# A change to a kernel

A Trainium2 kernel in Tile. Each change is traced through the code before it is run; then its result is given, and at the end why.

## The inputs

From the reference program:

~~~python
D_MODEL = 1024
BATCH = 1
SEQ = 2048
DEPTH = 1
CHUNK = 64
Q_BLOCK = 128
N_MIXERS = 2
EPS = 1e-6
NEG_INF = -1e30
N_MEM = 256
MEM_HEADS = 4
MEM_HEAD_DIM = 64
MEM_WIDTH = MEM_HEADS * MEM_HEAD_DIM
POOL_WINDOWS = (2, 4, 8, 16)
POOL_GROUPS = len(POOL_WINDOWS)
POOL_GROUP_DIM = 192
POOL_WIDTH = POOL_GROUPS * POOL_GROUP_DIM
MLA_HEADS = 6
QK_NOPE = 128
QK_ROPE = 64
V_HEAD = 128
Q_LORA = 384
KV_LORA = 256
MLA_WIDTH = MLA_HEADS * V_HEAD
ROPE_THETA = 10000.0
MIX_WIDTH = POOL_WIDTH + MEM_WIDTH
POOL_IN = POOL_WIDTH + MEM_WIDTH + MIX_WIDTH
MLA_IN = Q_LORA + KV_LORA + QK_ROPE + MEM_WIDTH + MIX_WIDTH
N_POOL_LAYERS = (DEPTH + N_MIXERS - 1) // N_MIXERS
N_MLA_LAYERS = DEPTH // N_MIXERS
kernel_name = "hybrid_pool_mla_memory_trunk"
_drawn_inputs = setup_inputs
def setup_inputs(seed: int = 0) -> dict:
    key = jax.random.key(seed)
    ks = jax.random.split(key, 20)
    f32 = jnp.float32
    def nrm(k, shape, fan_in):
        return jax.random.normal(k, shape, f32) * (fan_in ** -0.5)
    def gain(k, shape):
        return 1.0 + 0.02 * jax.random.normal(k, shape, f32)
    x = jax.random.normal(ks[0], (BATCH, SEQ, D_MODEL), f32)
    mem = jax.random.normal(ks[1], (BATCH, N_MEM, D_MODEL), f32)
    start = jax.random.randint(ks[2], (BATCH, 1), 0, 4096, dtype=jnp.int32)
    positions = (start + jnp.arange(SEQ, dtype=jnp.int32)[None, :]).astype(jnp.int32)
    return {
        "x": x,
        "mem": mem,
        "positions": positions,
        "norm_g": gain(ks[3], (DEPTH, D_MODEL)),
        "mem_norm_g": gain(ks[4], (D_MODEL,)),
        "w_mem_kv": nrm(ks[5], (DEPTH, D_MODEL, 2 * MEM_WIDTH), D_MODEL),
        "w_out": nrm(ks[6], (DEPTH, MIX_WIDTH, D_MODEL), MIX_WIDTH),
        "pool_w_in": nrm(ks[7], (N_POOL_LAYERS, D_MODEL, POOL_IN), D_MODEL),
        "pool_w_group": nrm(ks[8], (N_POOL_LAYERS, POOL_GROUPS, POOL_GROUP_DIM, POOL_GROUP_DIM), POOL_GROUP_DIM),
        "pool_scale": gain(ks[9], (N_POOL_LAYERS, POOL_WIDTH)),
        "mla_w_in": nrm(ks[10], (N_MLA_LAYERS, D_MODEL, MLA_IN), D_MODEL),
        "mla_q_norm_g": gain(ks[11], (N_MLA_LAYERS, Q_LORA)),
        "mla_w_uq": nrm(ks[12], (N_MLA_LAYERS, Q_LORA, MLA_HEADS * (QK_NOPE + QK_ROPE)), Q_LORA),
        "mla_kv_norm_g": gain(ks[13], (N_MLA_LAYERS, KV_LORA)),
        "mla_w_ukv": nrm(ks[14], (N_MLA_LAYERS, KV_LORA, MLA_HEADS * (QK_NOPE + V_HEAD)), KV_LORA),
        "final_norm_g": gain(ks[15], (D_MODEL,)),
    }
def setup_inputs(seed=0):
    import zlib
    import numpy as np
    out = dict(_drawn_inputs(seed))
    spreads = {}
    factors = {'norm_g': 5.063, 'mem_norm_g': 27.433, 'pool_scale': 21.235, 'final_norm_g': 8.17}
    for name, (base, spread) in spreads.items():
        noise = np.random.default_rng([zlib.crc32(name.encode()), seed]).standard_normal(out[name].shape)
        drawn = base * np.exp(spread * noise) if base else spread * noise
        out[name] = __import__('jax').numpy.asarray(drawn.astype(out[name].dtype))
    for name, factor in factors.items():
        out[name] = (out[name] * factor).astype(out[name].dtype)
    return out
~~~

## The kernel

This version passes the check below. Parts that the changes do not touch are left out, as marked.

~~~python
from contextlib import ExitStack
import concourse.bass as bass
import concourse.tile as tile
from concourse import mybir
from concourse.masks import make_identity
from concourse._compat import with_exitstack
F32 = mybir.dt.float32
F32R = mybir.dt.float32r
BF16 = mybir.dt.bfloat16
AF = mybir.ActivationFunctionType
ALU = mybir.AluOpType
AX = mybir.AxisListType
P = 128
D = 1024
S = 2048
KT = D // P
KH = KT // 2
BT = 512
NB = S // BT
QT = BT // P
NMEM = 256
GD = 192
NJ = 6
WINDOWS = (2, 4, 8, 16)
HALO = 16
EPS = 1e-6
N = HALO + BT
def _cast(nc, eng, hi, src):
    if eng == "pool":
        return nc.gpsimd.tensor_scalar(hi, src, 1.0, 1.0, ALU.mult, ALU.mult)
    if eng == "act":
        return nc.scalar.copy(hi, src)
    return nc.vector.tensor_copy(hi, src)
def _split(nc, hi, lo, src, hi_eng, lo_eng="dve"):
    _cast(nc, hi_eng, hi, src)
    e = nc.gpsimd if lo_eng == "pool" else nc.vector
    return e.tensor_tensor(out=lo, in0=src, in1=hi.bitcast(F32), op=ALU.subtract)
def _mm3(nc, ps, ahi, alo, bhi, blo, start, stop, **kw):
    nc.tensor.matmul(ps, lhsT=ahi, rhs=bhi, start=start, stop=False, **kw)
    nc.tensor.matmul(ps, lhsT=ahi, rhs=blo, start=False, stop=False, **kw)
    nc.tensor.matmul(ps, lhsT=alo, rhs=bhi, start=False, stop=stop, **kw)
@with_exitstack
def trunk(ctx, tc, x, xT, mem, memT, norm_g, mem_norm_g, w_mem, w_out, w_in, w_uT, w_g, p_scale, final_g,
          cinv, out):
    nc = tc.nc
    sp = nc.sync
# ... lines 47 to 53 stand in the diff
    up = pool("up", 2)
    sgp = pool("sgp", 2)
    att = pool("att", 2)
    small = pool("small", 4)
    ps_mm = pool("ps_mm", 4, space=bass.MemoryType.PSUM)
    ps_s = pool("ps_s", 2, space=bass.MemoryType.PSUM)
    ps_t = pool("ps_t", 2, space=bass.MemoryType.PSUM)
    dram = pool("dram", 1, space=bass.MemoryType.DRAM)
    def raw_tile(shape=(P, D)):
        return raw.tile(list(shape), F32, name="raw")
    def slot(n, shape=(P, KH, BT), dt=F32R):
        return sl.tile(list(shape), dt, name=f"x{n}")
    def zz(shape, dt=F32):
        n = 1
        for v in shape[1:]:
            n *= v
        t = zw.tile([P, HALO + D], dt, name="zz")[:, :n]
        if len(shape) == 3:
            t = t.rearrange("p (a b) -> p a b", a=shape[1])
        return t
    def long_tiles():
        return [att.tile([P, D], F32, name=n, **({} if n == "mq" else {"bufs": 1})) for n in ("mq", "mq", "pth", "ptl")]
    def sub(eng, o, a, b):
# ... lines 77 to 90 stand in the diff
    for g in range(0, 4, 2):
        load(out=wga[:, g:g + 2], in_=w_g[g:g + 2, 0:128, :].rearrange("g c e -> c g e"))
        load(out=wus[0][:, g:2 + 2 * g], in_=w_uT[0, :, g:2 + 2 * g])
    for l in range(2):
# ... lines 95 to 118 stand in the diff
    nc.scalar.dma_start(out=gm, in_=mem_norm_g)
    psc = const.tile([P, NJ], F32, name="psc")
    nc.scalar.dma_start(out=psc, in_=p_scale.rearrange("(j p) -> p j", p=P))
    ident = const.tile([P, P], F32, name="ident")
    make_identity(nc, ident)
    half = const.tile([P, QT], F32, name="half")
    nc.vector.memset(half, -0.5)
    halo = const.tile([P, NJ, HALO], F32, name="halo")
    nc.vector.memset(halo, 0.0)
    ci = const.tile([P, NJ, HALO], F32, name="ci")
    def rstd_of(ssq, n):
        v = small.tile([P, QT], F32, name="var")
        nc.vector.tensor_scalar(v[:, :n], ssq, 1.0 / D, EPS, ALU.mult, ALU.add)
        r = small.tile([P, QT], F32, name="rstd")
        nc.gpsimd.tensor_tensor(out=r[:, :n], in0=v[:, :n], in1=half[:, :n], op=ALU.pow)
        return r
    def rows_sq(src, t, acc):
        sp.dma_start(out=t, in_=src)
        nc.scalar.activation(out=t, in_=t, func=AF.Square, accum_out=acc)
# ... lines 138 to 222 stand in the diff
        X = x_slots((p,))[p]
        for k in range(0, KH, 2):
            rt = zz((P, 2, BT))
            sp.dma_start(out=rt, in_=xs_d[k:k + 2, :, AT[p], :].rearrange("k p t -> p k t"))
            for kk in range(2):
                _split(nc, X[0][:, k + kk, :], X[1][:, k + kk, :], rt[:, kk, :], "act")
        return X
    w_z = dram.tile([NJ, P, KT, P], F32, name="w_z")
    def fold():
        tails = [[pl.tile([P, 2, GD], F32R, name=n) for _ in range(2)] for pl, n in ((att, "pr"), (up, "u"))]
        for t in tails[0] + tails[1]:
            nc.vector.memset(t.bitcast(F32), 0.0)
        for l in range(2):
            r = slice(64 * l, 64 * l + 64)
            for a in range(2):
                _split(nc, tails[0][a][r, l, :], tails[1][a][r, l, :], wgb[r, a, :], "dve")
        for k in range(KT):
            zs = wus[k].rearrange("p g d -> p (g d)")
            ut = ch.tile([P, 2, 2, P], F32R, name=("wh", "wl")[k % 2])
            nc.scalar.copy(ut[:, 0], wus[k][:, 4:6, :])
            nc.gpsimd.tensor_tensor(out=ut[:, 1], in0=wus[k][:, 4:6, :], in1=ut[:, 0].bitcast(F32), op=ALU.subtract)
            pss = [ps_mm.tile([P, 2, GD], F32, name="mm") for _ in range(2)]
            for a, ps in enumerate(pss):
                for l in range(2):
                    nc.tensor.matmul(ps[:, l, :], lhsT=wus[k][:, 2 * a + l, :], rhs=wga[:, 2 * a + l, :], start=l == 0,
                                     stop=False)
                _mm3(nc, ps, ut[:, 0, a, :], ut[:, 1, a, :], tails[0][a], tails[1][a], False, True)
            for a, ps in enumerate(pss):
                c = slice(2 * a * GD, 2 * (a + 1) * GD)
# ... lines 252 to 258 stand in the diff
        ssm = small.tile([P, 2], F32, name="ssm", bufs=1)
        def long(name):
            return att.tile([P, D], F32, name=name, **({} if name == "mq" else {"bufs": 1}))
        mts = [long("mq").rearrange("p (k n) -> p k n", k=4) for _ in range(2)]
        wrs = [long(n) for n in ("pth", "ptl")]
        for c in range(2):
            sp.dma_start(out=mts[c], in_=memT[c])
        for c in range(2):
            sp.dma_start(out=wrs[c].rearrange("p (k n) -> p k n", k=2), in_=w_mem[c])
        for c in range(2):
            mt = mts[c]
            for kk in range(4):
                k = 4 * c + kk
                g = gm[:, k:k + 1]
                nc.scalar.mul(mh[c][:, kk, :], mt[:, kk, :], g)
                nc.vector.scalar_tensor_tensor(out=ml[c][:, kk, :], in0=mt[:, kk, :], scalar=g,
                                               in1=mh[c][:, kk, :].bitcast(F32), op0=ALU.mult, op1=ALU.subtract)
        pk = [pl.tile([P, NMEM], F32, name=n) for pl, n in ((ps_s, "sc"), (ps_t, "pt")) for _ in range(2)]
        for c in range(4):
            if c > 1:
                wrs.append(long("mq"))
                sp.dma_start(out=wrs[c].rearrange("p (k n) -> p k n", k=2), in_=w_mem[c])
            wr = wrs[c].rearrange("p (k n) -> p k n", k=2)
            for kk in range(2):
                k = 2 * c + kk
                hi, lo = chunk(wr[:, kk, :], "pool")
                xh, xl = mh[k // 4][:, k % 4, :], ml[k // 4][:, k % 4, :]
                for p in range(2):
                    w = slice(p * P, (p + 1) * P)
                    _mm3(nc, pk[p], hi[:, w], lo[:, w], xh, xl, k == 0, k == KT - 1)
                for t in range(2):
                    w = slice(t * P, (t + 1) * P)
                    _mm3(nc, pk[2 + t], xh[:, w], xl[:, w], hi[:, NMEM:], lo[:, NMEM:], k == 0, k == KT - 1)
        for t in range(2):
            rows_sq(mem[t * P:(t + 1) * P, :], long(("pth", "ptl")[t]), ssm[:, t:t + 1])
        rm = rstd_of(ssm, 2)
        rmb = up.tile([P, NMEM], F32, name="u")
        bcast_cols(rm, 2, rmb)
        nc.vector.tensor_scalar_mul(rmb, rmb, 0.125)
        for p in range(2):
            kf = att.tile([P, NMEM], F32, name="pr")
# ... lines 300 to 308 stand in the diff
            src = vf.rearrange("p (a h d) -> p a h d", a=2, h=2)
            for h in range(2):
                hi, lo = slice(64 * h, 64 * h + 64), slice(64 - 64 * h, 128 - 64 * h)
                _split(nc, vhl[:, t, :, h, hi], vhl[:, t, :, h, lo], src[:, :, h, :], "act")
    def chunk(src, hi_eng, shape=(P, BT), lo_eng="dve"):
        hi = ch.tile(list(shape), F32R, name="wh")
        lo = ch.tile(list(shape), F32R, name="wl")
        _split(nc, hi, lo, src, hi_eng, lo_eng)
        return hi, lo
    br_d = [dram.tile([NJ, P, 2, BT], F32, name=f"br_d{s}") for s in range(2)]
    g_d = [dram.tile([8, P, 2, BT], F32, name=f"g_d{s}") for s in range(2)]
    o_d = [dram.tile([2, P, 2, BT], F32, name=f"o_d{s}") for s in range(2)]
    q_d = [dram.tile([2, 2, P, 2, BT], F32, name=f"q_d{s}") for s in range(2)]
    def group(X, pair, take, between):
# ... lines 323 to 329 stand in the diff
        sub(g, s4, a12, s2)
# ... lines 331 to 337 stand in the diff
                     k == KH - 1, skip_group_check=onto is not None)
            between()
            return ps
        p1 = product(1)
        u2 = up.tile([P, BT], F32, name="u")
        nc.scalar.copy(u2, p1)
        p6 = product(6)
        add(nc.vector, u2, p6, u2)
        take(0, 0, product(2, 1), None)
        p5 = product(5)
        u4 = up.tile([P, BT], F32, name="u")
        add(nc.vector, u4, p5, u2)
        p7 = product(7)
# ... lines 351 to 358 stand in the diff
                add(nc.vector, src, ps, rest)
            q = zz((P, 2, BT), F32R)
            _split(nc, q[:, 0, :], q[:, 1, :], src, "act")
            for i in range(2):
                sp.dma_start(out=q_d[s][p, i, :, a, :], in_=q[:, i, :].bitcast(F32))
        return take
    def take_gate(s, j):
        def take(i, a, ps, rest):
            sg = sgp.tile([P, BT], F32, name="sg")
            if rest is not None:
                add(nc.vector, sg, ps, rest)
                ps = sg
            nc.scalar.activation(out=sg, in_=ps, func=AF.Silu)
            nc.scalar.dma_start(out=g_d[s][j + i, :, a, :], in_=sg)
# ... lines 373 to 379 stand in the diff
            if s == 0:
                nc.gpsimd.tensor_copy(halo[:, j, :], z[:, D:])
            gates = []
            for a in range(2):
                gates.append(sgp.tile([P, BT], F32, name="sg"))
                sp.dma_start(out=gates[a], in_=g_d[s][j, :, a, :])
            prev, off, sums = z, 0, {}
            for g in range(g1 + 1):
                step = 1 << g
# ... lines 389 to 396 stand in the diff
            for g, rr in ([(g0, slice(0, P))] if g0 == g1 else [(g0, slice(0, 64)), (g1, slice(64, P))]):
                if s == 0:
                    e = small.tile([P, HALO], F32, name="edge")
                    nc.vector.tensor_tensor(out=e[rr], in0=sums[g][rr, HALO:2 * HALO], in1=ci[rr, j, :], op=ALU.mult)
                nc.vector.scalar_tensor_tensor(out=yt[rr], in0=sums[g][rr, HALO:], scalar=1.0 / WINDOWS[g],
                                               in1=z[rr, HALO:], op0=ALU.mult, op1=ALU.subtract)
                if s == 0:
                    nc.vector.tensor_tensor(out=yt[rr, :HALO], in0=e[rr], in1=z[rr, HALO:2 * HALO], op=ALU.subtract)
            for a in range(2):
                v = yt[:, a * BT:(a + 1) * BT]
                nc.vector.scalar_tensor_tensor(out=v, in0=v, scalar=psc[:, j:j + 1], in1=gates[a], op0=ALU.mult,
                                               op1=ALU.mult)
            sp.dma_start(out=br_d[s][j], in_=yt.rearrange("p (a t) -> p a t", a=2))
# ... lines 410 to 415 stand in the diff
            else:
                add(nc.vector, v, ps, rest)
            left[i] -= 1
            if not left[i]:
                windows(j0 + i, zs[i])
        return take
    class Attention:
        def __init__(self, s):
            self.s = s
            self.probs, self.pts, self.mq = {}, {}, {}
            self.n = 0
        def where(self, i):
            ap, t = divmod(i, QT)
            return ap // 2, ap % 2, t
        def scores(self, i):
            a, p, t = self.where(i)
            if t == 0:
                mq = self.mq[a, p] = att.tile([P, 2, BT], F32R, name="mq")
                for h in range(2):
                    r, o = slice(64 * h, 64 * h + 64), slice(64 - 64 * h, 128 - 64 * h)
                    sp.dma_start(out=mq[r, h, :].bitcast(F32), in_=q_d[self.s][p, 0, r, a, :])
                    sp.dma_start(out=mq[o, h, :].bitcast(F32), in_=q_d[self.s][p, 1, r, a, :])
            mq = self.mq[a, p]
            ps = ps_s.tile([P, 2, NMEM], F32, name="sc")
# ... lines 440 to 446 stand in the diff
            su = small.tile([P, 2], F32, name="su")
            for h in range(2):
                nc.scalar.activation(out=pr[:, h, :], in_=ps[:, h, :], func=AF.Exp, bias=nm[:, h:h + 1],
                                     accum_out=su[:, h:h + 1])
            rc = small.tile([P, 2], F32, name="rc")
            nc.vector.reciprocal(rc, su)
            for h in range(2):
                nc.scalar.mul(pr[:, h, :], pr[:, h, :], rc[:, h:h + 1])
            self.probs[i] = pr
        def transposes(self, i):
            u, v = divmod(i, 2)
            if v == 0:
                self.pts[u] = tuple(att.tile([P, 4, NMEM], F32R, name=n, bufs=1) for n in ("pth", "ptl"))
            pr = self.probs.pop(i)
            ps = ps_t.tile([P, 4, P], F32, name="pt")
            for h in range(2):
                for kt in range(2):
                    nc.tensor.transpose(ps[:, 2 * h + kt, :], pr[:, h, kt * P:(kt + 1) * P], ident)
            c = slice(v * P, (v + 1) * P)
            _split(nc, self.pts[u][0][:, :, c], self.pts[u][1][:, :, c], ps, "act")
        def mix(self, u):
            a, p, t = self.where(2 * u)
            th, tl = self.pts.pop(u)
            ps = ps_s.tile([P, 2, NMEM], F32, name="sc")
            for h in range(2):
                for kt in range(2):
                    n = 2 * h + kt
                    for part in (th, tl):
                        nc.tensor.matmul(ps[:, h, :], lhsT=vhl[:, kt, p, h, :], rhs=part[:, n, :],
                                         start=kt == 0 and part is th, stop=kt == 1 and part is tl)
            pm = att.tile([P, NMEM], F32, name="pr")
            for h in range(2):
                r, o = slice(64 * h, 64 * h + 64), slice(64 - 64 * h, 128 - 64 * h)
                nc.scalar.copy(pm[r], ps[o, h, :])
                nc.vector.tensor_tensor(out=pm[r], in0=ps[r, h, :], in1=pm[r], op=ALU.add)
            sp.dma_start(out=o_d[self.s][p, :, a, t * P:t * P + NMEM], in_=pm)
        def step(self):
            n = self.n
            self.n += 1
            if n < 16:
                self.scores(n)
            if 1 <= n < 17:
                self.transposes(n - 1)
            if n >= 2 and n % 2 == 0 and n < 18:
                self.mix((n - 2) // 2)
    halves = [slice(0, BT), slice(BT, D)]
    def branch(s, e, bh, bl, rt):
        if e < NJ:
            sp.dma_start(out=rt, in_=br_d[s][e])
        else:
            sp.dma_start(out=rt, in_=o_d[s][e - NJ])
            for a in range(2):
                sg = sgp.tile([P, BT], F32, name="sg")
                sp.dma_start(out=sg, in_=g_d[s][e, :, a, :])
                nc.vector.tensor_tensor(out=rt[:, a, :], in0=rt[:, a, :], in1=sg, op=ALU.mult)
# ... lines 502 to 508 stand in the diff
        gf = []
        for c in halves:
            gf.append(up.tile([P, BT], F32, name="u"))
            sp.dma_start(out=gf[-1], in_=final_g[c].rearrange("(o d) -> o d", o=1).broadcast_to([P, BT]))
        r0 = 2 * s * BT
        NT = 2 * QT
        hs = []
        def load_rows():
            hs.extend(long_tiles() + [zz((P, D)) for _ in range(4)])
            for t in range(NT):
                sp.dma_start(out=hs[t], in_=x[r0 + t * P:r0 + (t + 1) * P, :])
        sso = small.tile([P, 3, NT], F32, name="sso", bufs=2)
        def finish(t):
            ro = small.tile([P, 1], F32, name="rstdo")
            nc.gpsimd.tensor_tensor(out=ro, in0=sso[:, 1, t:t + 1], in1=half[:, :1], op=ALU.pow)
            for c in halves if end else [slice(0, D)]:
                h = hs[t][:, c]
                if not end:
                    for n, g in zip(halves, gf):
                        nc.vector.scalar_tensor_tensor(out=h[:, n], in0=h[:, n], scalar=ro, in1=g, op0=ALU.mult,
                                                       op1=ALU.mult)
                elif c.start:
                    nc.vector.tensor_scalar_mul(h, h, ro)
                elif t < NT - 1:
                    nc.gpsimd.tensor_scalar(h, h, ro, 1.0, ALU.mult, ALU.mult)
                else:
                    nc.scalar.mul(h, h, ro)
                store = sp if end else nc.scalar
                store.dma_start(out=out[r0 + t * P:r0 + (t + 1) * P, c], in_=h)
        for dh in range(2):
            cols = halves[dh]
            pss = [[pl.tile([P, BT], F32, name=n)] for pl, n in [(ps_mm, "mm")] * 4 + [(ps_s, "sc")] * 2 + [(ps_t, "pt")] * 2]
# ... lines 541 to 547 stand in the diff
                rounds = [[(kk, t)] for kk in range(2) for t in range(NT)]
                if ic == 3:
                    rounds = [[(kk, t) for kk in range(2)] for t in range(NT)]
                for todo in rounds:
                    for kk, t in todo:
                        e = 2 * c + kk
                        tk = slice(t % QT * P, (t % QT + 1) * P)
                        ah, al = bh[t // QT, e // KH], bl[t // QT, e // KH]
                        _mm3(nc, pss[t][0], ah[:, e % KH, tk], al[:, e % KH, tk], ws[kk][0], ws[kk][1],
                             ic == 0 and kk == 0, ic == 3 and kk == 1)
            for t in range(NT):
                h = hs[t][:, cols]
                added = nc.vector.tensor_tensor(out=h, in0=pss[t][0], in1=h, op=ALU.add)
                acc, var = sso[:, 2, t:t + 1], sso[:, dh, t:t + 1]
                sum_sq(h, acc)
                nc.vector.tensor_scalar(var, acc, 1.0 / D, sso[:, 0, t:t + 1] if dh else EPS, ALU.mult, ALU.add)
                if end:
                    with tc.issue_after(added.ins):
                        (nc.vector if dh else nc.gpsimd).tensor_tensor(out=h, in0=h, in1=gf[dh], op=ALU.mult)
                if dh and t:
# ... lines 568 to 606 stand in the diff
    def open_half(s, hf):
        for i, (a, h) in enumerate(HALF):
            if h == hf:
                for m in range(2):
                    bhl[s][m][a, h] = slot(places[s][i][m])
    def bring(s, hf, es, by):
        if (0, hf) not in bhl[s][0]:
            open_half(s, hf)
# ... lines 615 to 622 stand in the diff
        elif dh and ic > 1:
            bring(1, 1, (2 * ic, 2 * ic + 1), "raw")
    for s in range(2):
        project_out(s, *bhl[s], ((0, 1, 2, 3), (0, 1, 2, 3)), some if s == 0 else lambda dh, ic: None)
def kernel(**inputs):
    import numpy as np
    import concourse.bacc as bacc
    from concourse.bass_utils import run_bass_kernel_spmd as run
    a = {k: np.asarray(v) for k, v in inputs.items()}
    c = np.ascontiguousarray
    x = c(a["x"][0])
    w_in = a["pool_w_in"][0]
    pw = NJ * P
    def tiles(w):
        return w.reshape(KT, P, -1, P).transpose(2, 1, 0, 3)
    ut = w_in[:, :pw].T.reshape(4, GD, KT, P)
    ua = ut[:, :P].transpose(2, 1, 0, 3)
    ub = ut[:, P:].reshape(2, 2 * 64, KT, P).transpose(2, 1, 0, 3)
    rows = np.arange(P)[:, None] + P * np.arange(NJ)[None, :]
    win = np.asarray(WINDOWS, np.float32)[rows // GD]
    cnt = np.minimum(np.arange(1, HALO + 1, dtype=np.float32)[None, None, :], win[:, :, None])
    args = {
        "x": x,
        "xT": c(x.reshape(NB, BT, KT, P).transpose(0, 3, 2, 1)),
        "mem": c(a["mem"][0]),
        "memT": c(a["mem"][0].reshape(NMEM, 2, 4, P).transpose(1, 3, 2, 0)),
        "norm_g": c(a["norm_g"][0].reshape(KT, P).T),
        "mem_norm_g": c(a["mem_norm_g"].reshape(KT, P).T),
        "w_mem": c(a["w_mem_kv"][0].reshape(4, 2, P, 2 * NMEM).transpose(0, 2, 1, 3)),
        "w_out": c(a["w_out"][0].reshape(4, 2, P, 2, BT).transpose(0, 3, 2, 1, 4)),
        "w_in": c(tiles(w_in[:, pw:])),
# ... lines 654 to 657 left out
        "cinv": (1.0 / cnt).astype(np.float32),
    }
    nc = bacc.Bacc("TRN2", target_bir_lowering=False, num_devices=1)
    aps = {k: nc.dram_tensor(f"in_{k}", v.shape, mybir.dt.from_np(v.dtype), kind="ExternalInput").ap()
           for k, v in args.items()}
    aps["out"] = nc.dram_tensor("out_y", (S, D), F32, kind="ExternalOutput").ap()
    with tile.TileContext(nc, schedule_with_timeline_sim=True) as tc:
        trunk(tc, **aps)
    r = run(nc, [{f"in_{k}": v for k, v in args.items()}], core_ids=[0])
    return r.results[0]["out_y"].reshape(1, S, D)
~~~

## The check

Each version is built for the chip and then run in the instruction-level simulator with its race detector on. The run must end, and the outputs must be finite and agree with the reference within bounds. A version can fail by a data race, a semaphore race, a deadlock, NaN or inf, wrong values, a read of memory that it has not written, or a refusal by the build. The simulator fills memory that was never written with NaN and refuses most reads of bytes that still belong to an earlier tile. Tile gives a tile its slot at its first write; tiles of one tag take their slots in the order in which the code first writes them, while other ready work may be reordered; a deadlock over slots is found when the kernel is built.

## Change 1, to the kernel above

~~~diff
--- before.py
+++ after.py
@@ -47,7 +47,7 @@
     pool = lambda name, bufs, **kw: ctx.enter_context(tc.tile_pool(name=name, bufs=bufs, **kw))
     const = pool("const", 1)
     sl = pool("sl", 1)
-    raw = pool("raw", 3)
+    raw = pool("raw", 4)
     st = pool("st", 3)
     ch = pool("ch", 4)
     zw = pool("zw", 4)
@@ -77,14 +77,15 @@
         return eng.tensor_tensor(out=o, in0=a, in1=b, op=ALU.subtract)
     def add(eng, o, a, b):
         return eng.tensor_tensor(out=o, in0=a, in1=b, op=ALU.add)
-    zeros = small.tile([P, BT], BF16, name="junk", bufs=1)
+    zeros = up.tile([P, BT], F32, name="u")
     nc.gpsimd.memset(zeros, 0.0)
+    zeros = zeros.bitcast(BF16)[:, :BT]
     idle = ps_t.tile([P, BT], F32, name="pt")
     for _ in range(7):
         nc.tensor.matmul(idle, lhsT=zeros[:, :P], rhs=zeros, start=True, stop=True)
     def load(**kw):
         return tc.keep_in_program_order(sp.dma_start(**kw))
-    PLACE = {1: (0, 1), 6: (2, 3), 2: (4, 5), 5: (6, 7), 7: (8, 9), 3: (10, 13), 4: (11, 12)}
+    PLACE = {1: (8, 9), 6: (10, 11), 2: (12, 13), 5: (0, 1), 7: (2, 3), 3: (4, 5), 4: (6, 7)}
     wga = raw_tile((P, 4, GD))
     wgb = st.tile([P, 2, GD], F32, name="s")
     wus = [t[:, :6 * P].rearrange("p (g d) -> p g d", g=6) for t in long_tiles() + [zz((P, D)) for _ in range(4)]]
@@ -95,24 +96,20 @@
         load(out=wgb[64 * l:64 * l + 64], in_=w_g[l::2, 128:192, :].rearrange("g c e -> c g e"))
     for k in range(1, KT):
         load(out=wus[k], in_=w_uT[k])
-    xrow, xq = [], {}
-    for a in range(2):
-        for n in (2 * a, 2 * a + 1):
-            t = slot(n, (P, 2, D), F32)
-            for i in range(2):
-                xrow.append(t[:, i, :])
-                r0 = (len(xrow) - 1) * P
-                load(out=xrow[-1], in_=x[r0:r0 + P, :])
-        for kh in range(2):
-            t = xq[a, kh] = slot({(0, 0): 10, (1, 0): 11, (1, 1): 12, (0, 1): 13}[a, kh], dt=F32)
-            for k in range(0, KH, 2):
-                load(out=t[:, k:k + 2, :], in_=xT[a, :, kh * KH + k:kh * KH + k + 2, :])
+    def load_rows_of(a):
+        rows = []
+        for i in range(QT):
+            if i % 2 == 0:
+                t = slot(8 + 2 * a + i // 2, (P, 2, D), F32)
+            rows.append(t[:, i % 2, :])
+            r0 = a * BT + i * P
+            load(out=rows[i], in_=x[r0:r0 + P, :])
+        return rows
     def load_pair(w1, w2, how=sp.dma_start):
         r1, r2 = raw_tile((P, KT, P)), raw_tile((P, KT, P))
         how(out=r1, in_=w1)
         how(out=r2, in_=w2)
         return r1, r2
-    pair0 = load_pair(w_in[0], w_in[1], load)
     gx = const.tile([P, KT], F32, name="gx")
     nc.scalar.dma_start(out=gx, in_=norm_g)
     gm = const.tile([P, KT], F32, name="gm")
@@ -138,85 +135,69 @@
     def bcast_cols(r, n, dst):
         ps = ps_mm.tile([P, BT], F32, name="mm")
         for t in range(n):
-            rb = small.tile([P, P], F32, name="rb", bufs=2)
+            rb = small.tile([P, P], F32, name="rb", bufs=1)
             nc.vector.tensor_copy(rb, r[:, t:t + 1].broadcast_to([P, P]))
             nc.tensor.matmul(ps[:, t * P:(t + 1) * P], lhsT=rb, rhs=ident, start=True, stop=True)
         nc.vector.tensor_copy(dst, ps[:, :n * P])
     xs_d = dram.tile([KH, P, 7, BT], F32, name="xs_d")
     AT = {1: 0, 7: 1, 2: 2, 3: 3, 5: 4, 6: 5, 4: 6}
-    def first_scales():
-        rbs = []
-        for a in range(2):
-            ss = small.tile([P, QT], F32, name="ss")
-            for t in range(QT):
-                r = xrow[a * QT + t]
-                nc.scalar.activation(out=r, in_=r, func=AF.Square, accum_out=ss[:, t:t + 1])
-            rb = sgp.tile([P, BT], F32, name="sg")
-            bcast_cols(rstd_of(ss, QT), QT, rb)
-            rbs.append(rb)
-        return rbs
+    def first_block(a):
+        rows = load_rows_of(a)
+        ss = small.tile([P, QT], F32, name="ss")
+        for t in range(QT):
+            nc.scalar.activation(out=rows[t], in_=rows[t], func=AF.Square, accum_out=ss[:, t:t + 1])
+        rb = sgp.tile([P, BT], F32, name="sg")
+        bcast_cols(rstd_of(ss, QT), QT, rb)
+        hl = [(slot(2 * a + 4 * kh), slot(2 * a + 4 * kh + 1)) for kh in range(2)]
+        for k0 in range(0, KT, 2):
+            rt = raw_tile((P, 2, BT))
+            load(out=rt, in_=xT[a, :, k0:k0 + 2, :])
+            for i in range(2):
+                k = k0 + i
+                v = rt[:, i, :]
+                nc.vector.scalar_tensor_tensor(out=v, in0=v, scalar=gx[:, k:k + 1], in1=rb, op0=ALU.mult, op1=ALU.mult)
+                _split(nc, hl[k // KH][0][:, k % KH, :], hl[k // KH][1][:, k % KH, :], v, "act")
+        return hl
     def combine(b11, b12, b21, b22, t1, t2, t4):
-        g = nc.gpsimd
+        g = nc.vector
         sub(g, t1, b12, b11)
         sub(g, t2, b22, t1)
         sub(g, b12, b22, b12)
         sub(g, t4, b21, t2)
-    def first_forms(rbs):
-        def quarter(a, kh, k):
-            v = xq[a, kh][:, k, :]
-            return nc.vector.scalar_tensor_tensor(out=v, in0=v, scalar=gx[:, kh * KH + k:kh * KH + k + 1], in1=rbs[a],
-                                                  op0=ALU.mult, op1=ALU.mult)
-        def place(p, k, v):
-            _split(nc, X[p][0][:, k, :], X[p][1][:, k, :], v, "act")
-        X = x_slots((1,))
-        for k in range(KH):
-            quarter(0, 0, k)
-            place(1, k, xq[0, 0][:, k, :])
-        X.update(x_slots((6, 2, 5, 7)))
-        t4s = [zz((P, 2, BT)) for _ in range(2)]
-        for k in range(KH):
-            quarter(1, 0, k)
-            quarter(1, 1, k)
-            quarter(0, 1, k)
-            b11, b12, b21, b22 = (xq[a, kh][:, k, :] for a, kh in ((0, 0), (1, 0), (0, 1), (1, 1)))
-            t1, t2 = (st.tile([P, BT], F32, name="s") for _ in range(2))
-            combine(b11, b12, b21, b22, t1, t2, t4s[k // 2][:, k % 2, :])
-            for p, v in ((6, t2), (2, b21), (5, t1), (7, b12)):
-                place(p, k, v)
-        X.update(x_slots((3, 4)))
-        for k in range(KH):
-            place(3, k, xq[1, 1][:, k, :])
-        for k in range(KH):
-            place(4, k, t4s[k // 2][:, k % 2, :])
-        return X
     def row_stats(s):
         ss = [small.tile([P, QT], F32, name="ss") for _ in range(2)]
         for a in range(2):
             for t in range(QT):
                 r0 = (2 * s + a) * BT + t * P
-                rows_sq(x[r0:r0 + P, :], zz((P, D)), ss[a][:, t:t + 1])
+                rows_sq(x[r0:r0 + P, :], raw_tile(), ss[a][:, t:t + 1])
         rows = dram.tile([2, QT, P], F32, name="rows")
         for a in range(2):
             sp.dma_start(out=rows[a].rearrange("t p -> p t"), in_=rstd_of(ss[a], QT))
         return rows
-    def stage_forms(s, k, rows):
-        rb = zz((P, 2, BT))
+    def stage_forms(s, k, rows, X):
+        rb = [st.tile([P, BT], F32, name="s") for _ in range(2)]
         for a in range(2):
-            sp.dma_start(out=rb[:, a, :], in_=rows[a].rearrange("t p -> (t p)").rearrange("(o f) -> o f", o=1)
+            sp.dma_start(out=rb[a], in_=rows[a].rearrange("t p -> (t p)").rearrange("(o f) -> o f", o=1)
                          .broadcast_to([P, BT]))
         r = []
         for kk in (k, k + KH):
-            rt = zz((P, 2, BT))
+            rt = raw_tile((P, 2, BT))
             sp.dma_start(out=rt, in_=xT[2 * s:2 * s + 2, :, kk, :].rearrange("b p t -> p b t"))
             for a in range(2):
                 nc.vector.scalar_tensor_tensor(out=rt[:, a, :], in0=rt[:, a, :], scalar=gx[:, kk:kk + 1],
-                                               in1=rb[:, a, :], op0=ALU.mult, op1=ALU.mult)
+                                               in1=rb[a], op0=ALU.mult, op1=ALU.mult)
             r.append(rt)
-        t = zz((P, 2, BT))
-        combine(r[0][:, 0, :], r[0][:, 1, :], r[1][:, 0, :], r[1][:, 1, :], t[:, 0, :], t[:, 1, :], rb[:, 0, :])
-        for i, v in enumerate((*r, t)):
-            nc.gpsimd.dma_start(out=xs_d[k, :, 2 * i:2 * i + 2, :], in_=v)
-        nc.gpsimd.dma_start(out=xs_d[k, :, 6, :], in_=rb[:, 0, :])
+        t = raw_tile((P, 2, BT))
+        t4 = st.tile([P, BT], F32, name="s")
+        b11, b12, b21, b22 = r[0][:, 0, :], r[0][:, 1, :], r[1][:, 0, :], r[1][:, 1, :]
+        t1, t2 = t[:, 0, :], t[:, 1, :]
+        combine(b11, b12, b21, b22, t1, t2, t4)
+        forms = {1: b11, 2: b21, 3: b22, 4: t4, 5: t1, 6: t2, 7: b12}
+        for p, v in forms.items():
+            if p in X:
+                _split(nc, X[p][0][:, k, :], X[p][1][:, k, :], v, "act")
+            else:
+                nc.gpsimd.dma_start(out=xs_d[k, :, AT[p], :], in_=v)
     def x_slots(ps):
         return {p: tuple(slot(n) for n in PLACE[p]) for p in ps}
     def x_later(p):
@@ -252,7 +233,7 @@
                 nc.scalar.copy(zs[:, c], ps.rearrange("p l e -> p (l e)"))
             nc.scalar.dma_start(out=w_z[:, :, k, :].rearrange("j p f -> p j f"), in_=wus[k])
     khi = const.tile([P, 2, 2, NMEM], F32R, name="khi")
-    klo = const.tile([P, 2, 2, NMEM], F32R, name="klo")
+    klo = const.tile([P, 2, NMEM], F32R, name="klo")
     vhl = const.tile([P, 2, 2, 2, P], F32R, name="vhl")
     def memory():
         mh, ml = ([zz((P, 4, NMEM), F32R) for _ in range(2)] for _ in range(2))
@@ -300,9 +281,8 @@
             nc.vector.tensor_tensor(out=kf, in0=pk[p], in1=rmb, op=ALU.mult)
             for h in range(2):
                 r, o = slice(64 * h, 64 * h + 64), slice(64 - 64 * h, 128 - 64 * h)
-                _split(nc, khi[r, p, h, :], klo[r, p, h, :], kf[r], "act")
+                _split(nc, khi[r, p, h, :], klo[r, p, :], kf[r], "act")
                 nc.scalar.dma_start(out=khi[o, p, h, :].bitcast(F32), in_=khi[r, p, h, :].bitcast(F32))
-                nc.scalar.dma_start(out=klo[o, p, h, :].bitcast(F32), in_=klo[r, p, h, :].bitcast(F32))
         for t in range(2):
             vf = att.tile([P, NMEM], F32, name="pr")
             nc.vector.tensor_scalar_mul(vf, pk[2 + t], rm[:, t:t + 1])
@@ -323,7 +303,7 @@
         r1, r2 = pair
         a11, a12, a21, a22 = r1[:, :KH], r1[:, KH:], r2[:, :KH], r2[:, KH:]
         s1, s2, s4 = (st.tile([P, KH, P], F32, name="s") for _ in range(3))
-        g = nc.gpsimd
+        g = nc.vector
         add(g, s1, a21, a22)
         sub(g, s2, s1, a11)
         sub(g, a21, a11, a21)
@@ -331,7 +311,7 @@
         forms = {1: a11, 2: a12, 3: s4, 4: a22, 5: s1, 6: s2, 7: a21}
         bank = {}
         def product(p, onto=None):
-            hi, lo = chunk(forms[p], "act", (P, KH, P), "pool" if p in (2, 5, 3) else "dve")
+            hi, lo = chunk(forms[p], "act", (P, KH, P))
             ps = bank[p] = bank[onto] if onto else ps_mm.tile([P, BT], F32, name="mm")
             for k in range(KH):
                 _mm3(nc, ps, hi[:, k, :], lo[:, k, :], X[p][0][:, k, :], X[p][1][:, k, :], k == 0 and not onto,
@@ -351,8 +331,22 @@
         take(1, 1, p7, u4)
         take(0, 1, product(3, 5), u2)
         take(1, 0, product(4, 7), u2)
-    def take_query(s):
-        def take(p, a, ps, rest):
+    def tile_in(xs, w, take, between):
+        wr = raw_tile((P, KT, P))
+        sp.dma_start(out=wr, in_=w)
+        ps = {a: ps_mm.tile([P, BT], F32, name="mm") for a in xs}
+        for kh in range(2):
+            hi, lo = chunk(wr[:, kh * KH:(kh + 1) * KH], "act", (P, KH, P))
+            for a, hl in xs.items():
+                for k in range(KH):
+                    _mm3(nc, ps[a], hi[:, k, :], lo[:, k, :], hl[kh][0][:, k, :], hl[kh][1][:, k, :], k + kh == 0,
+                         kh == 1 and k == KH - 1)
+                between()
+        for a in xs:
+            take(0, a, ps[a], None)
+    def take_query(s, p0):
+        def take(i, a, ps, rest):
+            p = p0 + i
             src = ps
             if rest is not None:
                 src = sgp.tile([P, BT], F32, name="sg")
@@ -373,7 +367,7 @@
         return take
     def take_pool(s, j0):
         zs = {}
-        left = {0: 2, 1: 2}
+        left = {}
         def windows(j, z):
             g0, g1 = (P * j) // GD, (P * j + 64) // GD
             nc.gpsimd.tensor_copy(z[:, :HALO], halo[:, j, :])
@@ -389,8 +383,9 @@
                 cur = zz((P, HALO + D))
                 rows = slice(0, P) if g <= g0 else slice(64, P)
                 o = off + step
-                nc.gpsimd.tensor_tensor(out=cur[rows, o:], in0=prev[rows, o:], in1=prev[rows, off:HALO + D - step],
-                                        op=ALU.add)
+                for c0, c1 in ((o, N), (N, HALO + D)):
+                    nc.gpsimd.tensor_tensor(out=cur[rows, c0:c1], in0=prev[rows, c0:c1],
+                                            in1=prev[rows, c0 - step:c1 - step], op=ALU.add)
                 prev, off = cur, o
                 sums[g] = cur
             yt = sums[g1][:, HALO:]
@@ -410,6 +405,7 @@
         def take(i, a, ps, rest):
             if i not in zs:
                 zs[i] = zz((P, HALO + D))
+                left[i] = 2
             v = zs[i][:, HALO + a * BT:HALO + (a + 1) * BT]
             if rest is None:
                 nc.scalar.copy(v, ps)
@@ -440,7 +436,8 @@
             for h in range(2):
                 c = slice(t * P, (t + 1) * P)
                 nc.tensor.matmul(ps[:, h, :], lhsT=mq[:, h, c], rhs=khi[:, p, h, :], start=True, stop=False)
-                nc.tensor.matmul(ps[:, h, :], lhsT=mq[:, h, c], rhs=klo[:, p, h, :], start=False, stop=True)
+                r = slice(64 * h, 64 * h + 64)
+                nc.tensor.matmul(ps[:, h, :], lhsT=mq[r, h, c], rhs=klo[r, p, :], start=False, stop=True)
             nm = small.tile([P, 2], F32, name="nm")
             nc.vector.tensor_reduce(out=nm, in_=ps, axis=AX.X, op=ALU.max, negate=True)
             pr = att.tile([P, 2, NMEM], F32, name="pr")
@@ -502,7 +499,7 @@
         for a in range(2):
             _split(nc, bh[a, e // KH][:, e % KH, :], bl[a, e // KH][:, e % KH, :], rt[:, a, :], "act")
     def sum_sq(src, acc):
-        junk = small.tile([P, BT], BF16, name="junk", bufs=1)[:, :src.shape[-1]]
+        junk = sgp.tile([P, BT], F32, name="sg")[:, :src.shape[-1]]
         nc.scalar.activation(out=junk, in_=src, func=AF.Square, accum_out=acc)
     def project_out(s, bh, bl, orders, between):
         end = s == 1
@@ -541,7 +538,7 @@
             for ic, c in enumerate(orders[dh]):
                 wr = raw_tile((P, 2, BT))
                 sp.dma_start(out=wr, in_=w_out[c, dh])
-                ws = [chunk(wr[:, kk, :], "pool") for kk in range(2)]
+                ws = [chunk(wr[:, kk, :], "act") for kk in range(2)]
                 if dh == 0 and ic == 2:
                     load_rows()
                 between(dh, ic)
@@ -568,39 +565,59 @@
                     with tc.issue_after(added.ins):
                         finish(t - 1)
         finish(NT - 1)
+    fold()
+    xa = first_block(0)
+    class Steps:
+        def __init__(self, s, start, every, hooks):
+            self.at, self.start, self.every, self.hooks, self.n = Attention(s), start, every, hooks, 0
+        def __call__(self):
+            self.n += 1
+            m = self.n - self.start
+            if m >= 0 and m % self.every == 0 and self.at.n < 18:
+                self.at.step()
+            for f in self.hooks.get(self.n, ()):
+                f()
+    def tile_of(s, kind, j, xs, between):
+        if kind == "q":
+            tile_in(xs, w_in[j], take_query(s, j), between)
+        elif kind == "g":
+            tile_in(xs, w_in[2 + j], take_gate(s, j), between)
+        else:
+            tile_in(xs, w_z[j], take_pool(s, j), between)
+    state = {}
+    X1 = {}
+    def stats():
+        sp.dma_start(out=ci, in_=cinv)
+        state["rows"] = row_stats(1)
+    def stage(k):
+        if not X1:
+            X1.update(x_slots((1, 6, 2)))
+        stage_forms(1, k, state["rows"], X1)
+    ALONE = [("q", 0), ("q", 1), ("g", 5), ("g", 4)]
+    BOTH = [("z", 5), ("g", 3), ("z", 4), ("g", 2), ("z", 3), ("g", 1), ("z", 2), ("g", 0), ("z", 1), ("z", 0), ("g", 6),
+            ("g", 7)]
+    hooks = {4: [memory], 20: [stats]}
+    for k in range(KH):
+        hooks[28 + 6 * k] = [lambda k=k: stage(k)]
+    steps = Steps(0, 9, 3, hooks)
+    for kind, j in ALONE[:2]:
+        tile_of(0, kind, j, {0: xa}, steps)
+    xb = first_block(1)
+    for kind, j in ALONE[2:]:
+        tile_of(0, kind, j, {0: xa}, steps)
+    for kind, j in ALONE:
+        tile_of(0, kind, j, {1: xb}, steps)
+    for kind, j in BOTH:
+        tile_of(0, kind, j, {0: xa, 1: xb}, steps)
+    for p in (5, 7, 3, 4):
+        X1[p] = x_later(p)
     PAIRS = [("q", 0), ("g", 4), ("z", 4), ("g", 2), ("g", 0), ("z", 2), ("z", 0), ("g", 6)]
     NP = 7 * len(PAIRS)
-    def project_in(s, X, hooks, pair, start):
-        at = Attention(s)
-        count = [0]
-        def between():
-            count[0] += 1
-            if count[0] >= start and (count[0] - start) % 2 == 0 and at.n < 18:
-                at.step()
-            if count[0] in hooks:
-                hooks[count[0]]()
-        for i, (kind, j) in enumerate(PAIRS):
-            if i or not pair:
-                ws = (w_in[0], w_in[1]) if kind == "q" else (w_in[2 + j], w_in[3 + j]) if kind == "g" else (w_z[j], w_z[j + 1])
-                pair = load_pair(*ws)
-            take = take_query(s) if kind == "q" else take_gate(s, j) if kind == "g" else take_pool(s, j)
-            group(X, pair, take, between)
-    fold()
-    X = first_forms(first_scales())
-    sp.dma_start(out=ci, in_=cinv)
-    state = {}
-    def stats():
-        state["rows"] = row_stats(1)
-    hooks = {2: memory, 10: stats}
-    for k, at in enumerate((22, 25, 28, 32)):
-        hooks[at] = lambda k=k: stage_forms(1, k, state["rows"])
-    X1 = {}
-    def later(p):
-        X1[p] = x_later(p)
-    FORMS = (1, 6, 2, 5, 7, 3, 4)
-    for i, p in enumerate(FORMS):
-        hooks[NP - 6 + i] = lambda p=p: later(p)
-    project_in(0, X, hooks, pair0, 14)
+    def project_in(s, X, between):
+        for kind, j in PAIRS:
+            pair = (w_in[0], w_in[1]) if kind == "q" else (w_in[2 + j], w_in[3 + j]) if kind == "g" else (w_z[j], w_z[j + 1])
+            take = take_query(s, 0) if kind == "q" else take_gate(s, j) if kind == "g" else take_pool(s, j)
+            group(X, load_pair(*pair), take, between)
     HALF = ((0, 0), (1, 0), (0, 1), (1, 1))
     places = [[PLACE[p] for p in ps] for ps in ((1, 6, 2, 5), (7, 3, 4, 1))]
     bhl = [({}, {}), ({}, {})]
@@ -615,8 +632,8 @@
         for e in es:
             rt = zz((P, 2, BT)) if by == "zz" else raw_tile((P, 2, BT))
             branch(s, e, *bhl[s], rt)
-    project_in(1, X1, {NP - 4: lambda: bring(0, 0, (0, 1, 2, 3), "zz"), NP - 2: lambda: bring(0, 1, (4, 5, 6, 7), "zz")},
-               None, 10)
+    project_in(1, X1, Steps(1, 10, 2, {NP - 4: [lambda: bring(0, 0, (0, 1, 2, 3), "zz")],
+                                       NP - 2: [lambda: bring(0, 1, (4, 5, 6, 7), "zz")]}))
     def some(dh, ic):
         if dh == 0 and ic > 1:
             bring(1, 0, (2 * ic - 4, 2 * ic - 3), "raw")
~~~

### Trace

1. The hunks, in order.
- `raw` pool: 3 to 4 slots of [P, D] fp32.
- `zeros` moves from tag `junk` (bf16) to `up` tag `u` (fp32, viewed as bf16).
- `PLACE` is renumbered: forms 1, 6, 2 in x8..x13, forms 5, 7, 3, 4 in x0..x7.
- `load_rows_of(a)` replaces the early loads; it uses slots x(8+2a) and x(9+2a).
- `pair0` is removed.
- `rb` goes to bufs=1. `first_block` fills x0..x7. `combine` moves to VectorE. `row_stats` and `stage_forms` move from `zz` to `raw` and `s`, and forms in `X` are split on the spot.
- `klo` shrinks to [P, 2, NMEM]; its copy DMA is removed.
- `group` uses VectorE throughout.
- New `tile_in` (tags `raw`, `mm`, `wh`, `wl`); `take_query` gains `p0`.
- `left` is filled lazily; the window add is cut in two.
- `scores`: the second matmul contracts 64 rows, `mq[r, h, c]` against `klo[r, p, :]`, into tag `sc`.
- `junk` moves to tag `sg`; the `w_out` cast moves to ScalarE.
- New driver: `Steps`, `ALONE`, `BOTH`, hooks at 4, 20, 28, 34, 40, 46.

2. SBUF. `raw` adds 4096 B per partition. `junk` frees 1024 B, `rb` 512 B, and `klo` drops from 4096 to 2048 B. The net is +512 B. The whole total is not summed here.

3. `zeros`: the fp32 memset writes 2048 B per partition, and the bf16 view `[:, :BT]` reads the first 1024 of them. All are written, by GpSimd in SBUF, which is legal.

4. Hook counts. `tile_in` calls `between()` once per (kh, a). The eight single tiles give n = 1..16, and the twelve `BOTH` tiles give 17..64. `memory` runs at n = 4, inside `("q", 1)` after its last matmuls. Attention steps fall at n = 9, 12, ..., 60, which is 18 steps. Step 0 reads `q_d[0][0]` for a = 0, written after n = 2. Step 4 (n = 21) needs p = 1, a = 0, written after n = 4. Step 8 (n = 33) needs a = 1, written after n = 10 and 12. Every query is stored before its read.

5. Slots at `memory`. `("q", 1)` holds one `mm` bank and `bcast_cols` takes a second of four. Its `wh`/`wl` chunks have all their readers issued already. `mh`/`ml` take four `zz` slots, and no `z` tile is open at n = 4. `take_query` then takes a `zz` whose previous readers are earlier in the program. No cycle forms.

6. Gates. `BOTH` runs z5 at n = 17..20, needing `g_d[0][5]` for both a, written in `ALONE`. z4 needs g4 (`ALONE`), and z3, z2, z1, z0 each follow g3, g2, g1, g0. `stats` loads `ci` at n = 20, before `take(0, a, ...)` of z5 reaches `windows`, so `ci` is written ahead of its first read.

7. `stage(k)`. n = 28 is the last call of z4 (25..28); 34 is mid g1's predecessor z3 (33..36); 40 ends g1; 46 is mid g0 (45..48). Each stage holds three `raw` tiles, plus the host tile's `wr` when kh = 1 is still to come: four of four. `s` holds `rb[0]`, `rb[1]`, `t4`: three of three. x8..x11 were released after the Square passes of `first_block`, and x12, x13 are fresh. `x_later` writes x0..x7 only after the last `BOTH` tile and reads `xs_d` at AT = 4, 1, 3, 6, the four forms `stage_forms` stores. The counts fit exactly.

8. Window add. With `N = HALO + BT` = 528 and o = 1, 3, 7, 15, the pieces [o, 528) and [528, 1040) read `prev[c0 - step:c1 - step]`, starting at `off`. The union equals the old range.

9. Arithmetic of the new `scores`. `mq[r, h]` holds q-hi of head h and `mq[o, h]` q-lo. The first matmul gives qhi·khi + qlo·khi, as `khi` is copied to both halves. The second gives qhi·klo. `klo[r, p, :]` is written for h = 0 on partitions 0..63 and for h = 1 on 64..127, so each read finds its own head. Only lo·lo is dropped, as in `_mm3`. The values hold.

10. PSUM use of those matmuls. `ps = ps_s.tile([P, 2, NMEM], F32, name="sc")` is 2 × 256 × 4 = 2048 B, one bank for both heads, on all 128 partitions. The four writes of one `scores` call are:
- A: h = 0, rows 0..127, columns 0..255, `start=True`.
- B: h = 0, rows 0..63, columns 0..255.
- C: h = 1, rows 0..127, columns 256..511, `start=True`.
- D: h = 1, rows 64..127, columns 256..511.

The written-bits are sound: C clears the bank after B is finished with its group, and D adds where C set them.

11. Is every pair of writes into that bank ordered? The Trainium skill, "TensorE: Matmul & The Clock Gate", says the row tile comes from the partition where `lhsT` and `rhs` start, and that matmuls in distinct row groups run concurrently, starting a few ns apart. B sits on row tile 0 and D on row tile 64, two different tiles of the 64-row mode. The Trainium skill, "PSUM — Partial Sum Buffer", says different row tiles may not access one bank at the same time, that software must synchronise them, and that such writes into one bank and quadrant raise the collision error even though the hardware does not stall. Tile gives two TensorE instructions queue order only, and that is not enough across row tiles of one mode that write one bank and quadrant. Here B and D share the tile `ps`.

12. Does C separate them? C uses all rows, and matmuls start and complete in program order, so on the array C stands between B and D. It is, though, no semaphore: no instruction of the PE waits for B's completion before D is issued. No other engine touches `ps` until `tensor_reduce` after D, so no cross-engine wait falls between them either. The passing kernel had only 128-row matmuls here, so the pair is new. B and D are two row-tile writes into one bank with no completion wait between them.

13. First occurrence: `scores(0)` at n = 9, inside `("q", 0)` for block 1, and again in all 32 calls. The bank layout is fixed by the tile shape, so it does not depend on the schedule.

14. Remainder. `take_query(s, 0)` keeps p = i for `group`. `left[i] = 2` is set on creation, and `tile_in` takes twice for z tiles. `junk` on `sg` has two slots, free during `project_out` apart from short-lived gates in `branch`. Operand rules for a 64-row float32r matmul at partition 64: the start partitions of both operands match and 64 is an allowed position; beyond that the Trainium skill does not say.

15. Weighing. Data flow, slot counts and values close in steps 2 to 9, with the exact fit of `raw` and `s` the tightest point. The one open fault is the pair B and D in bank `sc`, met at the first attention step on every schedule. The doubt is whether the full-array matmul C counts as separation. The forecast is a PSUM bank conflict between row tiles, reported as a data race.

Verdict before the run: it fails with a data race (chance of passing: 33 in 100).

### Result

The version failed with a data race.

~~~text
PsumBankConflict: PSUM bank conflict (core 0): PE WRITE(sc_843) and the earlier PE WRITE(sc_843) both use PSUM bank 4, partitions 0-31, and nothing orders them: the earlier instruction is PE instruction #248 and engine PE is only synchronized with PE instructions through #246. PSUM collision: two Tensor Engine matmuls from different row tiles (stationary operands at SBUF partitions 0 and 64, tiling mode 64x128) write the same PSUM bank quadrant (partitions 0-127 and 0-127) without ordering. The PE array runs different row tiles of one tiling mode concurrently; on trn2 this is NRT error 1004 (PSUM_COLLISION) at 4 or more fp32 columns per matmul and silently wrong sums at 1-2 columns.
Prior Instruction I-845 :  PE Matmult out=[dt.float32@sc_843_set:[[512, 128], [1, 256]]] in=[dt.float32r@klo_148_set:[[512, 64], [1, 256]], dt.float32r@mq_838_set:[[1024, 64], [1, 128]]] start_tensor_calc=False stop_tensor_calc=True tile_size=(64, 128) tile_position=(0, 0)  update:S[PE_49]+=2
Current Instruction I-847 :  PE Matmult out=[dt.float32@sc_843_set+256:[[512, 128], [1, 256]]] in=[dt.float32r@klo_148_set+32768:[[512, 64], [1, 256]], dt.float32r@mq_838_set+66048:[[1024, 64], [1, 128]]] start_tensor_calc=False stop_tensor_calc=True tile_size=(64, 128) tile_position=(64, 0)  update:S[PE_49]+=2
~~~

## Trying a fix

Steps 11 and 12 hold: I-845 and I-847 are their B and D, at tile positions (0, 0) and (64, 0) in sc_843. Contracting all rows of mq and klo removes both row tiles; it adds only qlo times the other head's klo, a lo-times-lo product.

~~~diff
--- before.py
+++ after.py
@@ -437,6 +437,5 @@
                 c = slice(t * P, (t + 1) * P)
                 nc.tensor.matmul(ps[:, h, :], lhsT=mq[:, h, c], rhs=khi[:, p, h, :], start=True, stop=False)
-                r = slice(64 * h, 64 * h + 64)
-                nc.tensor.matmul(ps[:, h, :], lhsT=mq[r, h, c], rhs=klo[r, p, :], start=False, stop=True)
+                nc.tensor.matmul(ps[:, h, :], lhsT=mq[:, h, c], rhs=klo[:, p, :], start=False, stop=True)
             nm = small.tile([P, 2], F32, name="nm")
             nc.vector.tensor_reduce(out=nm, in_=ps, axis=AX.X, op=ALU.max, negate=True)
~~~

All four matmuls of `scores` now start at partition 0 over 128 rows, as in the passing kernel, so queue order suffices. `klo` is written on every partition for each `p` and keeps its 2048 B. No tile or bank is added. The new risk is numerical: the cross-head residue, about the size of the dropped lo-lo term, should stay within bounds. A later fault in the new driver could still have been hidden. Chance of passing: 80 in 100.

The patched version passed the check.

The run confirms that 128-row contractions satisfy the checker and that the cross-head residue stays within the bounds. No fault that the first one hid showed. The patched version was not run on a chip. This is a cure: no 64-row tile is left in `scores`. It keeps the smaller `klo` and the dropped DMA, and gives up the clean `qhi·klo` product.

## Why change 1 failed

The message and the PSUM page cited in step 11 give the same rule: different row tiles of one tiling mode may not write one bank and quadrant at once, and software must order them. The kernel before the change was protected because all four matmuls of `scores` contracted 128 rows, so no pair came from different row tiles and queue order was enough.

On a chip (not run), overlapping writes of 256 columns raise error 1004; whether the 128-row matmul issued between the two keeps them apart stays open.

The trace in hindsight. Steps 10 to 12 decided it. One false phrase, in step 1: "`group` uses VectorE throughout"; ScalarE still does the `"act"` cast in `chunk` and `nc.scalar.copy(u2, p1)`. The counts of steps 2, 4, 6, 7, 8 and 13 recompute as written. The first result settles step 15's doubt for the checker: C does not count as separation. The passing run of the patched version bears out the space left unsummed in step 2 and the slot fits of steps 5 and 7. The build had also accepted the 64-row float32r operands of step 14, but the patched version no longer has them, so the values of step 9's 64-row form were not checked.

To carry over. When a change narrows a matmul's operands to a partition slice, list every matmul that writes the same PSUM tile and compare start partitions: writes from two row tiles of one mode into the same 32-partition quadrant of one bank need a completion wait or an explicit drain between them, or separate PSUM tiles. A full-array matmul between them did not satisfy the checker here. Where the other rows would add only a lo-times-lo term, contracting all rows also removes the row tiles.
